# A change to a kernel

A Trainium2 kernel in Tile. Each change is traced through the code before it is run; then its result is given, and at the end why.

## The inputs

From the reference program:

~~~python
D_MODEL = 1024
BATCH = 1
SEQ = 256
DEPTH = 2
MLA_HEADS = 8
MLA_NOPE_DIM = 64
MLA_ROPE_DIM = 32
MLA_V_DIM = 64
MLA_Q_LORA = 256
MLA_KV_LORA = 128
ROPE_THETA = 10000.0
FOX_HEADS = 8
FOX_HEAD_DIM = 64
Q_BLOCK = 128
D_FF = 3584
N_EXPERTS = 8
TOP_K = 2
RMS_EPS = 1e-6
MLA_WIDTH = MLA_HEADS * MLA_V_DIM
FOX_WIDTH = FOX_HEADS * FOX_HEAD_DIM
MLA_QK_DIM = MLA_NOPE_DIM + MLA_ROPE_DIM
IN_WIDTHS = (MLA_Q_LORA, MLA_KV_LORA, MLA_ROPE_DIM, FOX_WIDTH, FOX_WIDTH, FOX_WIDTH, FOX_HEADS, D_MODEL, D_MODEL)
IN_COLS = sum(IN_WIDTHS)
N_DENSE = (DEPTH + 1) // 2
N_MOE = DEPTH // 2
kernel_name = "hybrid_mla_fox_gated_moe_adaln"
_drawn_inputs = setup_inputs
def setup_inputs(seed: int = 0) -> dict:
    key = jax.random.key(seed)
    ks = iter(jax.random.split(key, 40))
    def nrm(shape, scale):
        return jax.random.normal(next(ks), shape, jnp.float32) * scale
    def gain(shape):
        return 1.0 + nrm(shape, 0.02)
    x = nrm((BATCH, SEQ, D_MODEL), 1.0)
    c = nrm((BATCH, D_MODEL), 1.0)
    offsets = jax.random.randint(next(ks), (BATCH, 1), 0, 2048, dtype=jnp.int32)
    positions = offsets + jnp.arange(SEQ, dtype=jnp.int32)[None, :]
    return {
        "x": x,
        "c": c,
        "positions": positions,
        "ada_w": nrm((DEPTH, 2, D_MODEL, 3 * D_MODEL), 0.5 * D_MODEL ** -0.5),
        "ada_b": nrm((DEPTH, 2, 3 * D_MODEL), 0.02),
        "norm_mix_g": gain((DEPTH, D_MODEL)),
        "norm_ffn_g": gain((DEPTH, D_MODEL)),
        "w_in": nrm((DEPTH, D_MODEL, IN_COLS), D_MODEL ** -0.5),
        "b_forget": jax.random.uniform(next(ks), (DEPTH, FOX_HEADS), jnp.float32, 1.0, 4.0),
        "q_norm_g": gain((DEPTH, MLA_Q_LORA)),
        "w_uq": nrm((DEPTH, MLA_Q_LORA, MLA_HEADS * MLA_QK_DIM), MLA_Q_LORA ** -0.5),
        "kv_norm_g": gain((DEPTH, MLA_KV_LORA)),
        "w_ukv": nrm((DEPTH, MLA_KV_LORA, MLA_HEADS * (MLA_NOPE_DIM + MLA_V_DIM)), MLA_KV_LORA ** -0.5),
        "w_branch_mla": nrm((DEPTH, MLA_WIDTH, D_MODEL), MLA_WIDTH ** -0.5),
        "w_branch_fox": nrm((DEPTH, FOX_WIDTH, D_MODEL), FOX_WIDTH ** -0.5),
        "w_out": nrm((DEPTH, D_MODEL, D_MODEL), D_MODEL ** -0.5),
        "dense_w_gate": nrm((N_DENSE, D_MODEL, D_FF), D_MODEL ** -0.5),
        "dense_w_up": nrm((N_DENSE, D_MODEL, D_FF), D_MODEL ** -0.5),
        "dense_w_down": nrm((N_DENSE, D_FF, D_MODEL), D_FF ** -0.5),
        "moe_w_router": nrm((N_MOE, D_MODEL, N_EXPERTS), D_MODEL ** -0.5),
        "moe_w_gate": nrm((N_MOE, N_EXPERTS, D_MODEL, D_FF), D_MODEL ** -0.5),
        "moe_w_up": nrm((N_MOE, N_EXPERTS, D_MODEL, D_FF), D_MODEL ** -0.5),
        "moe_w_down": nrm((N_MOE, N_EXPERTS, D_FF, D_MODEL), D_FF ** -0.5),
        "final_norm_g": gain((D_MODEL,)),
    }
def setup_inputs(seed=0):
    import zlib
    import numpy as np
    out = dict(_drawn_inputs(seed))
    spreads = {}
    factors = {'norm_mix_g': 8.0,
     'norm_ffn_g': 3.563,
     'q_norm_g': 8.0,
     'kv_norm_g': 8.0,
     'final_norm_g': 2.908}
    for name, (base, spread) in spreads.items():
        noise = np.random.default_rng([zlib.crc32(name.encode()), seed]).standard_normal(out[name].shape)
        drawn = base * np.exp(spread * noise) if base else spread * noise
        out[name] = __import__('jax').numpy.asarray(drawn.astype(out[name].dtype))
    for name, factor in factors.items():
        out[name] = (out[name] * factor).astype(out[name].dtype)
    return out
~~~

## The kernel

This version passes the check below. Parts that the changes do not touch are left out, as marked.

~~~python
from contextlib import ExitStack, contextmanager
import concourse.bass as bass
import concourse.tile as tile
from concourse import mybir
from concourse._compat import with_exitstack
F32 = mybir.dt.float32
F32R = mybir.dt.float32r
BF16 = mybir.dt.bfloat16
I32 = mybir.dt.int32
AF = mybir.ActivationFunctionType
OP = mybir.AluOpType
AX = mybir.AxisListType
P = 128
D = 1024
KT = D // P
# ... lines 16 to 21 left out
NE = 8
# ... lines 23 to 63 left out
):
# ... lines 65 to 67 left out
    wp = ctx.enter_context(tc.tile_pool(name="wp", bufs=1))
    sm = ctx.enter_context(tc.tile_pool(name="sm", bufs=2))
    ps = ctx.enter_context(tc.tile_pool(name="ps", bufs=1, space=PSUM))
    dr = ctx.enter_context(tc.tile_pool(name="dr", bufs=1, space=bass.MemoryType.DRAM))
    def pA():
        return ps.tile([P, 512], F32, tag="A", name="pA", bufs=4)
    def pB():
        return ps.tile([P, 512], F32, tag="B", name="pB", bufs=4)
# ... lines 76 to 95 left out
    class Stream:
        def __init__(self):
# ... lines 98 to 104 left out
            self.slots = [(wp, "raw", RAW_BUFS)] * RAW_BUFS
# ... lines 106 to 117 left out
        def dma(self, once=None):
# ... lines 119 to 122 left out
            ch["once"] = once is not None
            pool, tag, bufs = once or self.slots[self.turn % len(self.slots)]
            self.turn += once is None
            t = pool.tile([P, 2048], F32, tag=tag, name="raw", bufs=bufs)
# ... lines 127 to 137 left out
        def widen(self, pool, n, once):
            self.dma((once, "once", 1))
            k = self.turn % len(self.slots)
            more = [(pool, "rawx", n)] * n + [(wp, t, HL_BUFS) for t in ("hi", "lo") for _ in range(HL_BUFS)]
            self.slots = more + self.slots[k:] + self.slots[:k]
            self.turn = 0
            for _ in more:
                self.dma()
        def raw(self):
            self.nr += 1
            return self.raws[self.nr - 1]["tile"]
        def refill(self, n):
            for ch in self.raws[self.nr - n:self.nr]:
                if not ch["once"]:
                    self.dma()
        def step(self, after=None):
            with ExitStack() as order:
                for ins in self.gates if after is None else after:
                    order.enter_context(tc.issue_after(ins))
                rest = self.step_()
            if after is not None:
# ... lines 159 to 163 left out
        def step_(self):
            ch, it, last = self.items[self.ni]
            self.ni += 1
            raw = ch["tile"]
            if isinstance(it, Work):
                it.fn(raw)
            else:
                hi = wp.tile([P, 2048], F32R, tag="hi", name="hi", bufs=HL_BUFS)
                lo = wp.tile([P, 2048], F32R, tag="lo", name="lo", bufs=HL_BUFS)
                if it.zero is not None:
                    nc.gpsimd.memset(it.zero(hi).bitcast(F32), 0.0)
                    nc.gpsimd.memset(it.zero(lo).bitcast(F32), 0.0)
                for dst, src in it.parts:
                    act(dst(hi), src(raw), AF.Copy)
                self.out.append((hi, lo))
            def rest():
                if not isinstance(it, Work):
                    for dst, src in it.parts:
                        tt(dst(lo), src(raw), dst(hi), op=OP.subtract)
# ... lines 183 to 197 left out
        def late_pe(self):
            for h in self.held:
                h[2] = pA()
                h[3](h[2], h[0])
        def late_dve(self):
            for a, take, p, _ in self.held:
                take(p)
            self.held = []
        def pop(self):
            self.run_deferred()
            self.popped += 1
            while len(self.out) < self.popped + HL_BUFS - 1 and self.ni < len(self.items):
                self.step()
            return self.out[self.popped - 1]
    W = Stream()
    full = lambda n=2048: (lambda t: t[:, :n])
    grid = lambda n, k=KT, a=0, b=None: (
        lambda t: t[:, :k * n].rearrange("p (k f) -> p k f", f=n)[:, :, a:n if b is None else b])
    rows = lambda w: w.rearrange("(k p) f -> p k f", p=P)
    def chunk_ws(w, a, n=256):
        W.chunk([(grid(n, w.shape[0] // P), rows(w[:, a:a + n]))], [Unit([(full(w.shape[0] // P * n),) * 2])])
    def chunk_wm(w, a):
        for h in range(2):
            W.chunk([(grid(512, 4), rows(w[512 * h:512 * h + 512, a:a + 512]))], [Unit([(full(),) * 2])])
    def chunk_rows(w, r):
        for h in range(2):
            W.chunk([(grid(D, 2), rows(w[r + 256 * h:r + 256 * h + 256, :]))], [Unit([(full(),) * 2])])
    def chunk_block(e, a, w, k):
        for r in range(0, D, k * P):
            for m in (moe_w_gate, moe_w_up):
                W.chunk([(grid(2 * w, k), rows(m[0, e][r:r + k * P, a:a + 2 * w]))], [])
    def chunk_down(e, a, w, k):
        for r in range(a, a + 2 * w, 2 * P):
            W.chunk([(grid(D, 2), rows(moe_w_down[0, e][r:r + 2 * P, :]))], [])
    def chunk_in_a(l):
        chunk_ws(w_in[l], 0)
        raw_a = lambda a, b: grid(160, KT, a, b)
        raw_f = lambda t: t[:, KT * 160:KT * 168].rearrange("p (k f) -> p k f", f=8)
        dst = lambda a, b: grid(256, KT, a, b)
# ... lines 237 to 239 left out
        W.chunk([(raw_a(0, 160), rows(w_in[l][:, 256:416])), (raw_f, rows(w_in[l][:, 1952:1960]))],
                [Unit(parts, zero=dst(136, 160))])
    def chunk_lora(l):
        raw_q = lambda a, b: (lambda t: t[:, :1536].rearrange("p (k h f) -> p k h f", k=2, h=H)[:, :, :, a:b])
        dst = lambda a, b: (lambda t: t[:].rearrange("p (k h f) -> p k h f", k=2, h=H)[:, :, :, a:b])
        W.chunk([(grid(768, 2), rows(w_uq[l]))],
                [Unit([(dst(0, 96), raw_q(0, 96)), (dst(96, 112), raw_q(80, 96)), (dst(112, 128), raw_q(64, 80))])])
        W.chunk([(full(1024), w_ukv[l])],
                [Unit([(lambda t, b=b: t[:, b * 512:b * 512 + 512].rearrange("p (h f) -> p h f", f=HD),
                        grid(P, H, b * HD, b * HD + HD)) for b in range(2)])])
    def chunk_ada(l, i, j, fn):
        for h in range(2):
            W.chunk([(grid(512, 4), rows(ada_w[l, i][512 * h:512 * h + 512, j * 512:j * 512 + 512]))],
                    [Work(lambda raw, h=h: fn(raw, h))])
# ... lines 254 to 289 left out
    pt = pA()
    nc.tensor.transpose(pt[:, 0:8], cr, ident[:8, :8])
    sc = cst.tile([P, KT], F32, name="sc")
    act(sc, pt[:, 0:8], AF.Silu)
    mod = [[cst.tile([P, 24], F32, name=f"mod{l}{i}") for i in range(2)] for l in range(DEPTH)]
    gsc = [[cst.tile([P, KT], F32, name=f"gsc{l}{i}") for i in range(2)] for l in range(DEPTH)]
    gate_b = {}
    accs = {}
    def ada_acc(raw, h):
        w3 = grid(512, 4)(raw)
# ... lines 300 to 313 left out
    def ada_cols(l, i, j, a):
        p = pA()
# ... lines 316 to 325 left out
    def ada_first(l, i, j):
        def fn(raw, h):
            if h == 0:
                ada_acc(raw, h)
                return
            p = pA()
            w3 = grid(512, 4)(raw)
# ... lines 333 to 341 left out
    def ada_fn(l, i, j):
        def fn(raw, h):
            a = ada_acc(raw, h)
            if h == 1:
                W.defer(2, lambda: ada_cols(l, i, j, a))
        return fn
    def ada_bcast_fn(l, i, j):
        def fn(raw, h):
            a = ada_acc(raw, h)
# ... lines 351 to 353 left out
            if h == 1:
                W.hold(a, take, lambda p, a_: mm(p, ones, a_, start=True, stop=True))
# ... lines 356 to 402 left out
    STEPS = [(e + a, i) for e in range(0, NE, 2) for i in range(len(BLOCKS)) for a in range(2)]
# ... lines 404 to 409 left out
    W.prime()
# ... lines 411 to 419 left out
    def rope_tables(pool):
        ang = pool.tile([P, S], F32, tag="yh0", name="ang")
        kk = pool.tile([P, S], F32, tag="yl0", name="kk")
        nc.vector.tensor_copy(kk, posi)
        ts(ang, kk, invc, None, op0=OP.mult)
        ts(kk, ang, 1.0 / TWO_PI, None, op0=OP.mult)
        ts(kk, kk, MAGIC, None, op0=OP.add)
        ts(kk, kk, -MAGIC, None, op0=OP.add)
        for cc in (C1, C2, C3):
            stt(ang, kk, -cc, ang, op0=OP.mult, op1=OP.add)
        ts(ang, ang, 3.1415925, -3.1415925, op0=OP.min, op1=OP.max)
        act(kk, ang, AF.Sin, scale=0.5)
        act(trig[:, 2, :], ang, AF.Sin)
        tt(kk, kk, kk, op=OP.mult)
        ts(trig[:, 0, :], kk, -2.0, 1.0, op0=OP.mult, op1=OP.add)
# ... lines 435 to 437 left out
    xT = xp.tile([P, KT, S], F32, tag="xT", name="xT")
    for g in range(4):
        p = pA()
# ... lines 441 to 446 left out
    sqr = wp.tile([P, 2048], F32R, tag="hi", name="hi", bufs=HL_BUFS)
# ... lines 448 to 453 left out
    class Sums:
# ... lines 455 to 458 left out
        def add(self, k):
            sq = sm.tile([P, S], F32, tag="sq", name="sq", bufs=3)
            self.sq_ins = act(sq, xT[:, k, :], AF.Square).ins
            if k in self.direct:
                if k == self.direct[-1] and self.t is not None and k - 1 in self.direct:
                    self.part(self.t, False, False)
                    self.t = None
                self.part(sq, k == self.direct[0], k == self.direct[-1] and self.t is None)
            elif self.t is None:
# ... lines 468 to 478 left out
    def warm(n):
        if n:
            p = pB()
            for _ in range(n):
                mm(p[:, 0:P], ones, ones, start=True, stop=True)
    def norm_of(sums, between=None, cols=True, first=None):
        if first is None:
            with in_order(ENG.PE):
                if sums.t is not None:
# ... lines 488 to 493 left out
        if between is not None:
# ... lines 495 to 534 left out
    def modulate(l, i, pss):
        _, r = norm_of(pss, W.late_pe) if isinstance(pss, Sums) else pss
        hh = hl.tile([P, KT, S], F32R, tag="hh", name="hh")
        hL = hl.tile([P, KT, S], F32R, tag="hl", name="hL")
# ... lines 539 to 542 left out
        with in_order(ENG.DVE, ENG.Activation):
            first(0)
            for k in range(KT):
                a = act(hh[:, k, :], us[k], AF.Identity, bias=mod[l][i][:, k:k + 1])
                if k + 1 < KT:
                    first(k + 1)
                v = stt(hL[:, k, :], us[k], mod[l][i][:, k:k + 1], hh[:, k, :], op0=OP.add, op1=OP.subtract)
                if k == (GK if l + i else GK0):
                    W.gates = [a.ins, v.ins]
        W.late_dve()
# ... lines 553 to 561 left out
    def unit_ws(o, u, xh, xl, kts=KT, n=256, m0=0):
# ... lines 563 to 568 left out
    def two_ws(hh, hL):
        u = [W.pop() for _ in range(2)]
        p = [pA() for _ in range(2)]
        for k in range(KT):
            for i in range(2):
                h3, l3 = [a[:].rearrange("p (k f) -> p k f", f=256) for a in u[i]]
                for m in range(2):
                    f = slice(m * P, m * P + P)
                    ws3(p[i][:, m * S:m * S + S], h3[:, k, f], l3[:, k, f], hh[:, k, :], hL[:, k, :],
                        k == 0 and m == 0, k == KT - 1 and m == 1, skip_group_check=True)
        return p
    def mixer(l, pss, router=None):
        with tc.tile_pool(name=f"me{l}", bufs=1, reuse_waits="tile") as me, \
# ... lines 582 to 609 left out
            def f_proj(dst, half, scale):
                p = pA()
                unit_ws(p, W.pop(), hh, hL)
# ... lines 613 to 639 left out
            uq = W.pop()
            qh = uq[0][:].rearrange("p (k h f) -> p k h f", k=2, h=H)
            ql = uq[1][:].rearrange("p (k h f) -> p k h f", k=2, h=H)
            for h2 in range(4):
                p = pA()
# ... lines 645 to 652 left out
            ukv = W.pop()
            for g in range(2):
                p = pA()
# ... lines 656 to 664 left out
            for t in range(NT):
                p = pA()
# ... lines 667 to 679 left out
            def att_s(j):
                b, g = divmod(j, H // 2)
                ps_ = [pB() for _ in range(2)]
# ... lines 683 to 721 left out
            def att_v(j):
                b, g = divmod(j, H // 2)
                v = (vm, vf)[b]
                p = pA()
                two = [(64 * a, slice(128 * g + 64 * a, 128 * g + 64 * a + 64), st.pop(2 * j + a)) for a in range(2)]
                for o, f, pt_ in two:
                    mm(p[o:o + 64, 0:S], v[:, 0, f], pt_[:, 0:S], start=True, stop=False)
                for o, f, pt_ in two:
# ... lines 730 to 732 left out
            def filler():
                pv = [pA() for _ in range(NT)]
                for half in range(2):
                    u = W.pop()
                    for t in range(NT):
                        for k in range(4):
                            kk2 = 4 * half + k
                            wm3(pv[t], u[0][:, k * 512:k * 512 + 512], u[1][:, k * 512:k * 512 + 512],
                                hh[:, kk2, t * P:t * P + P], hL[:, kk2, t * P:t * P + P], kk2 == 0, kk2 == KT - 1)
# ... lines 742 to 745 left out
                for g in range(8):
                    p = pA()
                    unit_ws(p, W.pop(), hh, hL)
                    if g % 4 == 0:
                        sg[g // 4] = mx.tile([P, KT, S], F32, tag=("qT", "kT")[g // 4], name="sg")
# ... lines 751 to 762 left out
            for _ in fill:
# ... lines 764 to 766 left out
            mh = hl.tile([P, KT, S], F32R, tag="hh", name="mh")
            ml = hl.tile([P, KT, S], F32R, tag="hl", name="ml")
            for half in range(2):
                pp = []
                for b in range(2):
                    u = W.pop()
                    for g in range(2):
                        p = pA()
# ... lines 775 to 786 left out
            for g in range(4):
                p = pA()
                unit_ws(p, W.pop(), mh, ml)
                for a in range(2):
# ... lines 791 to 794 left out
                    if router is not None and m < 6:
                        router(m)
            return pss
    def dense(pss):
        with tc.tile_pool(name="ff", bufs=2, reuse_waits="tile") as fp:
            hh, hL = modulate(0, 1, pss)
            yp = [pB() for _ in range(4)]
            def down(prev, u, first, last):
                ah, al = prev
                h3 = u[0][:].rearrange("p (a f) -> p a f", f=D)
                l3 = u[1][:].rearrange("p (a f) -> p a f", f=D)
                for a in range(2):
                    for m in range(KT):
# ... lines 808 to 813 left out
            for i in range(14):
                if i == 0:
                    pg, pu = two_ws(hh, hL)
                else:
                    pg, pu = pA(), pA()
                    unit_ws(pg, W.pop(), hh, hL)
                sl = fp.tile([P, 512], F32, tag="sl", name="sl")
                act(sl, pg, AF.Silu)
                if i > 0:
                    unit_ws(pu, W.pop(), hh, hL)
                tt(sl, sl, pu, op=OP.mult)
                ah = fp.tile([P, 2, S], F32R, tag="ah", name="ah", bufs=4)
                al = fp.tile([P, 2, S], F32R, tag="al", name="al", bufs=4)
                sl3 = sl[:].rearrange("p (a s) -> p a s", a=2)
                act(ah, sl3, AF.Copy)
                tt(al, sl3, ah, op=OP.subtract)
                q.append((ah, al))
                if (i >= 2 and i % 2 == 0) or i == 13:
                    for _ in range(2):
                        down(q.pop(0), W.pop(), nd == 0, nd == 13)
                        nd += 1
            pss2 = Sums((1, 3, 5, 7))
            for m in range(KT):
                stt(xT[:, m, :], yp[m // 2][:, (m % 2) * S:(m % 2) * S + S], mod[0][1][:, 16 + m:17 + m], xT[:, m, :],
                    op0=OP.mult, op1=OP.add)
                pss2.add(m)
            return pss2
    def moe(l, pss):
        with tc.tile_pool(name="mo", bufs=1, reuse_waits="tile") as mo, \
                tc.tile_pool(name="mv", bufs=2, reuse_waits="tile") as mv, \
                tc.tile_pool(name="rx", bufs=1, reuse_waits="tile") as rx, ExitStack() as late:
            once = tc.tile_pool(name="once", bufs=1, reuse_waits="tile")
            W.widen(rx, RAWX_BUFS, once.__enter__())
            mt = None
            h1 = mo.tile([P, NT, D], F32R, tag="h1", name="h1")
            h2 = mo.tile([P, NT, D], F32R, tag="h2", name="h2")
            XG = {}
            OHM = {}
            def onehot(e):
                oh = mv.tile([P, NT, 2 * P], F32R, tag="oh", name="oh", bufs=1)
                for t in range(NT):
                    for a in range(2):
                        ts(oh[:, t, a * P:a * P + P], slot, rank[:, t, e + a:e + a + 1], None, op0=OP.is_equal)
                OHM[e] = oh
            def modulated(p, xg, k, n):
                g_, s_ = gsc[l][1][:, k:k + 1], mod[l][1][:, k:k + 1]
                if k in MD:
                    ts(xg[:, k, 0:n], p, g_, s_, op0=OP.mult, op1=OP.add)
                else:
                    act(xg[:, k, 0:n], p, AF.Identity, scale=g_, bias=s_)
            def gather(e, ks=range(KT), bank=pB):
                oh = OHM[e]
                if e not in XG:
                    XG[e] = mv.tile([P, KT, 2 * P], F32, tag="xg", name="xg", bufs=1)
                for k in ks:
                    p = bank()
                    n = 0
                    for hp in (h1, h2):
                        for t in range(NT):
                            mm(p[:, 0:S], hp[:, t, k * P:k * P + P], oh[:, t, :], start=(n == 0), stop=(n == 3))
                            n += 1
                    modulated(p[:, 0:S], XG[e], k, S)
            cPE, cAD = {}, {}
            def count(e):
                load = lambda *engines: nc.values_load(cnt[0:1, e:e + 1], engines=list(engines), min_val=0, max_val=S)
                cPE[e] = load(ENG.PE)
                cAD[e] = load(ENG.Activation, ENG.DVE)
            def more(cs, e, fn):
                with tc.If(cs[e] > S0):
                    with in_order(ENG.PE):
                        fn(0)
                        with tc.If(cs[e] > S0 + SG):
                            with in_order(ENG.PE):
                                fn(1)
            def unit(st, ahead=()):
                e, w, nk, (G, U) = st["e"], st["w"], st["nk"], st["p"][:2]
                xg, o = XG[e - e % 2], (e % 2) * P
                two = [W.raw() for _ in range(2)]
                for kk in range(nk):
                    k = st["k"]
                    for raw, bank in zip(two, (G, U)):
                        for c in range(2):
                            w0 = (2 * kk + c) * w
                            mm(bank[64 * c:64 * c + 64, 0:w], xg[:, k, o:o + S0], raw[:, w0:w0 + w],
                               start=k == 0, stop=k == KT - 1)
                    st["raw"].append((k, kk, two))
# ... lines 900 to 917 stand in the diff
                                q = 64 * (m ^ g) + 32 * c
# ... lines 919 to 925 stand in the diff
                e, w, p = st["e"], st["w"], st["p"]
                sl = sm.tile([P, 512], F32, tag="acc", name="sl")
                act(sl[:, 0:w], p[0][:, 0:w], AF.Silu)
                tt(sl[:, 0:w], sl[:, 0:w], p[1][:, 0:w], op=OP.mult)
                st["sl"] = sl
            def gated_more(st):
                e, w, p = st["e"], st["w"], st["p"]
                sg = sm.tile([P, 512], F32, tag="acc", name="sg")
                def fn(g):
                    a, b = slice(64 * g, 64 * g + 64), slice(64 - 64 * g, 128 - 64 * g)
                    act(sg[b, 0:w], p[2 + g][a, 0:w], AF.Silu)
                    tt(am[e % 2][a, 0:w], sg[b, 0:w], p[2 + g][b, 0:w], op=OP.mult)
                more(cAD, e, fn)
            def trans(st):
                n = st["w"] // P
                p = pA()
                for k in range(n):
                    nc.tensor.transpose(p[:, k * P:k * P + P], st["sl"][:, k * P:k * P + P], ident)
                at = mt.tile([P, 512], F32, tag="at", name="at")[:].rearrange("p (a s) -> p a s", s=P)
                nc.scalar.copy(at[:, 0:n, :], p[:, 0:n * P].rearrange("p (a s) -> p a s", s=P))
                st["at"] = at
            def turn_more(st):
                for k in range(st["w"] // P):
                    nc.tensor.transpose(st["pm"][:, k * P:k * P + P], am[st["e"] % 2][:, k * P:k * P + P], ident)
            def copy_more(st):
                n = st["w"] // P
                with tc.If(cAD[st["e"]] > S0):
                    nc.scalar.copy(atm[:, 0:n, :], st["pm"][:, 0:n * P].rearrange("p (a s) -> p a s", s=P))
            Y = {}
            def down(st, first, last, ahead=()):
                e, n, at = st["e"], st["w"] // P, st["at"]
                if first:
                    Y[e] = [pB() for _ in range(2)]
                y, ym = Y[e]
                todo = []
                for h in range(n):
                    raw = W.raw()
                    for i in range(2):
                        c, f = divmod(2 * h + i, n)
                        a, z = first and h == i == 0, last and h == n - 1 and i == 1
                        for d in range(2):
                            mm(y[64 * d:64 * d + 64, :], at[:, f, 64 * c:64 * c + 64],
                               raw[:, i * D + 512 * d:i * D + 512 * d + 512], start=a, stop=z)
                        todo.append((raw, i, c, f, a, z))
                    if h < len(ahead):
                        ahead[h]()
                def fn(g):
                    for raw, i, c, f, a, z in todo:
                        for d in range(4):
                            mm(ym[32 * d:32 * d + 32, S * g:S * g + S],
                               atm[:, f, 64 * g + 32 * c:64 * g + 32 * c + 32],
                               raw[:, i * D + S * d:i * D + S * d + S], start=a and g == 0, stop=z,
                               skip_group_check=True)
                more(cPE, e, fn)
                W.refill(n)
            xp_ = {}
            def split1(t, g):
                act(h1[:, t, g * 512:g * 512 + 512], xp_[t, g], AF.Copy, scale=rc[:, t:t + 1])
            def split2(t, g):
                o = slice(g * 512, g * 512 + 512)
                stt(h2[:, t, o], xp_[t, g], rc[:, t:t + 1], h1[:, t, o], op0=OP.mult, op1=OP.subtract)
            def between():
                for k in (6, 7):
                    router(k)
                lgs = sm.tile([P, S], F32, tag="u", name="lgs", bufs=2)
                nc.scalar.copy(lgs[0:8], pl[0:8, 0:S])
                for t in range(NT):
                    for g in range(2):
                        p = pA()
                        for k in range(4):
                            nc.tensor.transpose(p[:, k * P:k * P + P], xT[:, 4 * g + k, t * P:t * P + P], ident)
                        xp_[t, g] = p
                    nc.tensor.transpose(pt[:, 8 * t:8 * t + 8], lgs[0:8, t * P:t * P + P], ident[:8, :8])
            pl = rl[0]
            pt = pl[:, S:S + 24]
            L = mo.tile([P, NT, NE], F32, tag="L", name="L")
            with in_order(ENG.PE, ENG.Activation, ENG.DVE):
                rc, pm = norm_of(pss, between, cols=False)
                for t in range(NT):
                    stt(L[:, t, :], pt[:, 8 * t:8 * t + 8], rc[:, t:t + 1], tb, op0=OP.mult, op1=OP.add)
                order = [(t, g) for g in range(2) for t in range(NT)]
                for o in order:
                    split1(*o)
                x2 = xp.tile([P, NT, D], F32, tag="xT", name="x2")
                def keep(t, g):
                    nc.scalar.copy(x2[:, t, g * 512:g * 512 + 512], xp_[t, g])
                finish, weigh = routing(mo, L, pm)
                split2(0, 0)
                keep(0, 0)
                finish()
                onehot(0)
                for o in order[1:]:
                    split2(*o)
                keep(*order[1])
                gather(0, range(4))
                st = block(0, BLOCKS[0])
                unit(st, [lambda k=k: gather(0, (k,)) for k in range(4, KT)])
                for o in order[2:]:
                    keep(*o)
            am = [mv.tile([P, 512], F32, tag="am", name="am") for _ in range(2)]
            for a in am:
                nc.gpsimd.memset(a, 0.0)
            yv = mv.tile([P, D], F32, tag="yv", name="yv", bufs=1)
            nc.gpsimd.memset(yv[S0:P, :], 0.0)
            OHT = {}
            def onehot_t(e, dt=F32R):
                oh = OHM[e - e % 2]
                a = e % 2
                p = pA()
                for t in range(NT):
                    mm(p[:, t * P:t * P + P], oh[:, t, a * P:a * P + P], idr, start=True, stop=True)
                o = mt.tile([P, S], dt, tag="oht", name="oht")
                nc.scalar.copy(o, p[:, 0:S])
                OHT[e] = o
            def scatter(e, o, g, *vs):
                f = slice(g * 512, g * 512 + 512)
                for t in range(NT):
                    p = pA()
                    for n, v in enumerate(vs):
                        mm(p, o[:, t * P:t * P + P], v, start=n == 0, stop=n == len(vs) - 1)
                    stt(x2[:, t, f], p, comb[:, t, e:e + 1], x2[:, t, f], op0=OP.mult, op1=OP.add)
            def rows_of(e):
                y, ym = Y.pop(e)
                for d in range(2):
                    a, f = slice(64 * d, 64 * d + 64), slice(512 * d, 512 * d + 512)
                    tt(yv[0:S0, f], y[a, :], gate_b["g"][a, f], op=OP.mult)
                def fn(g):
                    for d in range(4):
                        a, f = slice(32 * d, 32 * d + 32), slice(S * d, S * d + S)
                        tt(yv[S0 + SG * g:S0 + SG * g + SG, f], ym[a, S * g:S * g + S], gate_b["g"][a, f], op=OP.mult)
                more(cAD, e, fn)
            def rows_split(g):
                f = slice(g * 512, g * 512 + 512)
                yh = mv.tile([P, 512], F32R, tag="yh", name="yh", bufs=1)
                yl = mv.tile([P, 512], F32R, tag="yl", name="yl", bufs=1)
# ... lines 1061 to 1067 stand in the diff
                copy_more(st)
            done = []
            with in_order(ENG.PE):
                count(0)
                for n, (e, i) in enumerate(STEPS):
# ... lines 1073 to 1083 stand in the diff
                        scatter(er, OHT[er], 0, *vs)
                        vs = rows_split(1)
# ... lines 1086 to 1101 stand in the diff
                        mt = late.enter_context(tc.tile_pool(name="mt", bufs=2, reuse_waits="tile"))
                        atm = mt.tile([P, 4, P], F32, tag="atm", name="atm", bufs=1)
                    if n == 1:
                        weigh()
                    ahead = []
                    if i == len(BLOCKS) - 1 and e % 2 == 1 and e + 1 < NE:
                        onehot(e + 1)
                        ahead = [lambda k=k: gather(e + 1, (k, k + 1), pA) for k in range(0, KT, 2)]
                    if prev is not None:
                        down(prev, i == 1, i == 0, ahead)
                    if i == 2:
                        onehot_t(e, F32R if e + 1 < NE else F32)
                    if n > 0:
                        trans(st)
                    if rows is not None:
                        scatter(er, OHT.pop(er), 1, *vs)
                    done.append(st)
                    if i == 0 and n > 1:
                        rows_of(e - 2)
                        vs = rows_split(0)
# ... lines 1122 to 1128 stand in the diff
                        vs = rows_split(g) if e < NE - 1 else (yv[:, g * 512:g * 512 + 512],)
                        scatter(e, OHT[e], g, *vs)
            overflow(mo, mv, mt, h1, h2, modulated, scatter, yv)
            fs = mo.tile([P, NT, 4], F32, tag="fs", name="fs")
            junk = [mt.tile([P, 512], F32, tag="at", name="junk") for _ in range(2)]
            h = [slice(g * 512, g * 512 + 512) for g in range(2)]
            with in_order(ENG.DVE, ENG.Activation):
                act(fs[:, 0, 3:4], x2[:, 0, 0:1], AF.Sqrt, scale=0.0, bias=ones[:, 0:1])
                act(junk[0], x2[:, 0, h[0]], AF.Square, accum_out=fs[:, 0, 0:1])
                for t, g in ((1, 0), (1, 1), (0, 1)):
                    stt(junk[1], x2[:, t, h[g]], 1.0, x2[:, t, h[g]], op0=OP.mult, op1=OP.mult,
                        accum_out=fs[:, t, g:g + 1])
                tt(fs[:, :, 2], fs[:, :, 0], fs[:, :, 1], op=OP.add)
                act(fs[:, :, 2], fs[:, :, 2], AF.Sqrt, bias=epsc, scale=1.0 / D)
                tt(x2[:, 1, h[0]], x2[:, 1, h[0]], gfin[:, h[0]], op=OP.mult)
                nc.vector.reciprocal(fs[:, :, 3], fs[:, :, 2])
                stt(x2[:, 0, h[0]], x2[:, 0, h[0]], fs[:, 0, 3:4], gfin[:, h[0]], op0=OP.mult, op1=OP.mult)
                nc.sync.dma_start(out[0, 0:P, h[0]], x2[:, 0, h[0]])
                act(x2[:, 1, h[0]], x2[:, 1, h[0]], AF.Copy, scale=fs[:, 1, 3:4])
                nc.scalar.dma_start(out[0, P:2 * P, h[0]], x2[:, 1, h[0]])
                for t in range(NT):
                    stt(x2[:, t, h[1]], x2[:, t, h[1]], fs[:, t, 3:4], gfin[:, h[1]], op0=OP.mult, op1=OP.mult)
                    nc.sync.dma_start(out[0, t * P:t * P + P, h[1]], x2[:, t, h[1]])
    rank = cst.tile([P, NT, NE], F32, name="rank")
    comb = cst.tile([P, NT, NE], F32, name="comb")
    ovf = cst.tile([1, 1], I32, name="ovf")
    cnt = cst.tile([1, NE], I32, name="cnt")
    slot = cst.tile([P, P], F32, name="slot")
    nc.gpsimd.iota(slot, pattern=[[1, P]], base=0, channel_multiplier=0, allow_small_or_imprecise_dtypes=True)
    before = cst.tile([P, NT, NE, NE], F32, name="before")
    nc.gpsimd.iota(before, pattern=[[0, NT], [-1, NE], [1, NE]], base=0, channel_multiplier=0,
                   allow_small_or_imprecise_dtypes=True)
    ts(before, before, 0.0, 1.0, op0=OP.is_ge, op1=OP.add)
    idr = cst.tile([P, P], F32R, name="idr")
    nc.scalar.activation(idr, ident, AF.Copy)
    tri = cst.tile([P, P], BF16, name="tri")
    ts(tri, jp, 0.0, None, op0=OP.is_gt)
    onb = cst.tile([P, P], BF16, name="onb")
    nc.vector.memset(onb, 1.0)
    wr = cst.tile([P, KT, NE], F32, name="wr")
    tb = cst.tile([P, NE], F32, name="tb")
    gate_b["g"] = cst.tile([P, D], F32, name="gateb")
    gate_b["b"] = gate_b["g"]
    def routing(mo, L, p):
        tag = lambda n, w=NE, dt=F32: mo.tile([P, NT, w], dt, tag=n, name=n)
        four = lambda n: sm.tile([P, NT, NE, NE], F32, tag="sq", name=n, bufs=3)
        gt, ge = four("rgt"), four("rge")
        lo_ = L[:].rearrange("p t (o e) -> p t o e", o=1).to_broadcast([P, NT, NE, NE])
        le_ = L[:].rearrange("p t (e o) -> p t e o", o=1).to_broadcast([P, NT, NE, NE])
        tt(gt, lo_, le_, op=OP.is_gt)
        tt(ge, lo_, le_, op=OP.is_ge)
        tt(gt, gt, ge, op=OP.add)
        tt(gt, gt, before, op=OP.is_ge)
        n = tag("rn")
        nc.vector.tensor_reduce(n, gt, axis=AX.X, op=OP.add)
        msk = tag("msk", NE, BF16)
        ts(msk, n, 2.0, None, op0=OP.is_lt)
        mm(p[:, 0:8], tri, msk[:, 0, :], start=True, stop=True)
        mm(p[:, 8:16], onb, msk[:, 0, :], start=True, stop=False)
        mm(p[:, 8:16], tri, msk[:, 1, :], start=False, stop=True)
        mm(p[:, 16:24], onb, msk[:, 0, :], start=True, stop=False)
        mm(p[:, 16:24], onb, msk[:, 1, :], start=False, stop=True)
        a = tag("rd")
        most = mo.tile([P, 16], F32, tag="most", name="most")[:, 0:1]
        ts(a, msk, -1000.0, 1000.0, op0=OP.mult, op1=OP.add)
        def finish():
            tt(rank, a, p[:, 0:16].rearrange("p (t e) -> p t e", t=NT), op=OP.add)
            nc.vector.tensor_reduce(most, p[:, 16:24], axis=AX.X, op=OP.max)
            nc.vector.tensor_copy(cnt, p[0:1, 16:24])
        def weigh():
            m = tag("rm", 2)
            bc = lambda i: m[:, :, i:i + 1].to_broadcast([P, NT, NE])
            nc.vector.tensor_reduce(m[:, :, 0:1], L, axis=AX.X, op=OP.max)
            tt(comb, L, bc(0), op=OP.subtract)
            act(comb, comb, AF.Exp)
            tt(comb, comb, msk, op=OP.mult)
            nc.vector.tensor_reduce(m[:, :, 1:2], comb, axis=AX.X, op=OP.add)
            nc.vector.reciprocal(m[:, :, 1:2], m[:, :, 1:2])
            tt(comb, comb, bc(1), op=OP.mult)
            nc.vector.tensor_copy(ovf, most[0:1])
        return finish, weigh
    def overflow(mo, mv, mt, h1, h2, modulated, scatter, yv):
        most = nc.values_load(ovf[0:1, 0:1], min_val=0, max_val=S)
        with tc.If(most > P):
            with tc.For_i(0, NE, 1) as i:
# ... lines 1214 to 1216 left out
                def weights(src, k):
                    t = wp.tile([P, 2048], F32, tag="raw", name="raw", bufs=RAW_BUFS)
                    nc.sync.dma_start(t[:].rearrange("p (k f) -> p k f", k=k), rows(src))
                    return t
                oh = mv.tile([P, NT, 2 * P], F32R, tag="oh", name="oh", bufs=1)
# ... lines 1222 to 1225 left out
                xg = mv.tile([P, KT, 2 * P], F32, tag="xg", name="xg", bufs=1)
# ... lines 1227 to 1243 left out
                y = [pB() for _ in range(2)]
                for j in range(7):
                    gu = []
                    for w in (wg, wu):
                        p = pA()
                        for half in range(2):
                            u = weights(w[512 * half:512 * half + 512, j * 512:j * 512 + 512], 4)
                            for k in range(4):
                                kk2 = 4 * half + k
                                mm(p, xg[:, kk2, 0:P], u[:, k * 512:k * 512 + 512], start=kk2 == 0, stop=kk2 == KT - 1)
# ... lines 1254 to 1260 left out
                    at = mt.tile([P, 512], F32, tag="at", name="at")[:].rearrange("p (a s) -> p a s", s=P)
# ... lines 1262 to 1275 left out
                for tab in (rank, comb):
                    mvd = mo.tile([P, NT, NE], F32, tag="mvd", name="mvd")
                    nc.vector.tensor_copy(mvd[:, :, 0:NE - 1], tab[:, :, 1:NE])
                    nc.vector.tensor_copy(tab[:, :, 0:NE - 1], mvd[:, :, 0:NE - 1])
    pss = norm_of(None, first=xsum)
    for n in range(10):
        W.step()
        if n == 3:
            warm(WD)
        if n == 0:
            pt = pA()
            nc.tensor.transpose(pt[:, 0:128], prm, ident)
            nc.scalar.copy(prmc, pt[:, 0:128])
    pt = pA()
# ... lines 1290 to 1292 left out
    with tc.issue_after(W.gates[0]):
        nc.scalar.dma_start(wr, moe_w_router[0].rearrange("(k p) e -> p k e", p=P))
    with tc.issue_after(W.gates[0]):
# ... lines 1296 to 1298 left out
    def router(k):
        if k == 0:
            rl.append(pB())
            for n in range(KT):
                mm(rl[0][:, S + 16:S + 24], mod[1][1][:, n:n + 1].to_broadcast([P, P]), wr[:, n, :], start=(n == 0),
                   stop=(n == KT - 1))
# ... lines 1305 to 1307 left out
        mm(rl[0][0:8, 0:S], wr[:, k, :], u, start=(k == 0), stop=(k == KT - 1))
# ... lines 1309 to 1336 left out
~~~

## The check

Each version is built for the chip and then run in the instruction-level simulator with its race detector on. The run must end, and the outputs must be finite and agree with the reference within bounds. A version can fail by a data race, a semaphore race, a deadlock, NaN or inf, wrong values, a read of memory that it has not written, or a refusal by the build. The simulator fills memory that was never written with NaN and refuses most reads of bytes that still belong to an earlier tile. Tile gives a tile its slot at its first write; tiles of one tag take their slots in the order in which the code first writes them, while other ready work may be reordered; a deadlock over slots is found when the kernel is built.

## Change 1, to the kernel above

~~~diff
--- before.py
+++ after.py
@@ -900,18 +900,18 @@
                     st["k"] += 1
                     if kk < len(ahead):
                         ahead[kk]()
-            def units(st):
-                while st["k"] < KT:
+            def units(st, to=KT):
+                while st["k"] < to:
                     unit(st)
-            def units_more(st, old=None):
+            def units_more(st):
                 e, w = st["e"], st["w"]
                 xg, o = XG[e - e % 2], (e % 2) * P + S0
-                st["p"] += [pA() for _ in range(2)]
+                if len(st["p"]) == 2:
+                    st["p"] += [pA() for _ in range(2)]
+                todo, st["raw"] = st["raw"], []
                 def fn(g):
-                    if g == 0 and old is not None:
-                        turn_more(old)
                     H_ = st["p"][2 + g]
-                    for k, kk, two in st["raw"]:
+                    for k, kk, two in todo:
                         for m, raw in enumerate(two):
                             for c in range(2):
                                 w0 = (2 * kk + c) * w
@@ -919,7 +919,7 @@
                                 mm(H_[q:q + 32, 0:w], xg[:, k, o + SG * g:o + SG * g + SG], raw[:, w0:w0 + w],
                                    start=k == 0, stop=k == KT - 1)
                 more(cPE, e, fn)
-                W.refill(2 * KT // st["nk"])
+                W.refill(2 * len(todo) // st["nk"])
             def block(e, blk):
                 return {"e": e, "w": blk[1], "nk": blk[2], "k": 0, "p": [pA() for _ in range(2)], "raw": []}
             def gated_units(st):
@@ -1061,7 +1061,7 @@
                 nc.scalar.copy(yh, yv[:, f])
                 tt(yl, yv[:, f], yh, op=OP.subtract)
                 return yh, yl
-            def last_down(st):
+            def turns_more(st):
                 st["pm"] = pA()
                 with tc.If(cPE[st["e"]] > S0):
                     turn_more(st)
@@ -1073,11 +1073,13 @@
                     prev = done[n - 2] if n >= 2 else None
                     if n > 0:
                         st = block(e, BLOCKS[i])
-                    units(st)
+                    units(st, KT // 2 if i else KT)
                     if n == 0:
                         count(1)
                     if n == 1:
                         trans(done[0])
+                    if prev is not None:
+                        turns_more(prev)
                     rows = n - 1 if n > 2 and STEPS[n - 1][1] == 0 else None
                     if rows is not None:
                         er = STEPS[n - 1][0] - 2
@@ -1086,16 +1088,11 @@
                     if i == 1 and e % 2 == 1 and e + 1 < NE:
                         count(e + 1)
                         count(e + 2)
-                    old = prev if prev is not None and prev["e"] == e else None
-                    if prev is not None:
-                        if old is None:
-                            last_down(prev)
-                        else:
-                            prev["pm"] = pA()
-                    units_more(st, old)
+                    units_more(st)
+                    if i:
+                        units(st)
+                        units_more(st)
                     gated_units(st)
-                    if old is not None:
-                        copy_more(prev)
                     gated_more(st)
                     if n == 0:
                         once.__exit__(None, None, None)
@@ -1122,7 +1119,7 @@
                 gfin = rx.tile([P, 2048], F32, tag="rawx", name="gfin", bufs=RAWX_BUFS)[:, 0:D]
                 nc.scalar.dma_start(gfin, bcast_rows(final_norm_g, 1))
                 for e in (NE - 2, NE - 1):
-                    last_down(done[e - NE])
+                    turns_more(done[e - NE])
                     down(done[e - NE], False, True)
                     rows_of(e)
                     for g in range(2):
~~~

### Trace

1. The diff, in order.
- `units(st, to=KT)`: stops at a chosen k; touches G and U (two tag "A" banks), `XG`, raw tiles.
- `units_more(st)`: loses `old`; allocates the two H tiles only if `len(st["p"]) == 2`; takes `st["raw"]` into `todo` and empties it; refills `2 * len(todo) // nk` chunks.
- `last_down` becomes `turns_more`: tag "A" tile `pm`, then `atm`.
- The step loop: `units(st, KT // 2 if i else KT)`; `turns_more(prev)` moves ahead of the scatter for every `prev`; `units_more`, and for i > 0 a second `units` and `units_more`; the later `copy_more(prev)` goes.
- Tail: the call is renamed.

2. Loop split by hand. `STEPS` gives n=0 (0,0), n=1 (1,0), n=2 (0,1), n=3 (1,1), and so on, so `done[n - 2]` is the same expert's preceding block, or for i=0 the last block of expert e-2. `BLOCKS` is not printed. A raw tile holds 2048 columns and `grid(2 * w, k)` fills 2·w·nk of them, so w=512 goes with nk=2 and w=256 with nk=4 if the tile is full. For nk=2, `units(st, 4)` runs two units (k=0..3) and the second call two more (k=4..7). For nk=4 it would be one and one. Could a larger nk break it? With nk=8 the first call would reach k=8, the second would do nothing, `todo` would be empty, and `raws[nr-0:nr]` is empty. Each k is therefore consumed exactly once.

3. n=0: `st` comes from before the loop with one unit already run, so `st["raw"]` already holds entries. `units(st, KT)` appends the rest, `units_more` takes all eight, and `i` is 0, so no second call. `st["p"]` grows from 2 to 4 once. For i > 0 the first call grows it to 4 and the second finds length 4, so both halves use the same H tiles.

4. Is the H accumulation correct over two calls? Each stored k goes with its tuple, and `start=k == 0, stop=k == KT - 1` use that k. The first call has k=0..3 with the start at k=0, the second k=4..7 with the stop at k=7. The outputs are `H_[q:q + 32, 0:w]` with q = 64*(m^g)+32*c, four quadrants of 0, 32, 64 and 96. The Trainium skill's PSUM page says that a `first_mm` clears a bank on only the quadrants written, so each of the four starts clears its own quadrant. Between the calls `units(st)` writes G and U, which are separate tiles with banks of their own, and neither G nor U has a start there since k ≥ 4. H bits survive, and the sum is complete.

5. Could one call's `If` be taken and the other's not? Both test `cPE[e] > S0` and `> S0 + SG`; `count` loads cPE[e] for a new expert only (`count(e + 1)`, `count(e + 2)` at i=1 of an odd e), so the value is equal both times. H[1] is first written in the nested block and then continued in a later nested block; `ym` in `down` also carries a sum from one step's `If` into a later step's. `gated_more` reads H under the same thresholds from `cAD[e]`, loaded from the same `cnt` element. No unwritten H is read.

6. Tag "A" slots, 4 banks, at a middle step, n=10 (i=1, a=0). First-write order: G, U in `units`; `pm` in `turns_more`; two scatter tiles; H0, H1 in the first `units_more`. G and U now stay open through H's first half, so H0 and H1 need both other banks. Can those be held by something needing later PE work? `pm` is released by `copy_more`, which needs only the transposes before it and `atm` free of the previous step's `down`, already earlier on PE. The scatter tiles are released by `stt` into `x2`, which needs `x2` itself, `comb` and the matmuls. Earlier H tiles are released by the previous `gated_more`, and the trans tile by its scalar copy. None waits on this step's H. From the first H write to `gated_units` no `pA()` is called: the second `units` passes no `ahead`. Peak held is G, U, H0, H1 = 4, which fits, and no cycle forms.

7. At i=0 steps with a `prev` (n=8): G, U complete, `pm` written, copied and released, then H. `last_down` also ran transposes and copy back to back there; only its place against the scatter changes. At n=9 the scatter follows `pm` instead of preceding it; they share no tile apart from the slots, and each has an independent reader.

8. `am` timing: `turn_more` reads `am[e % 2]`, written by `gated_more(prev)` at n-2. Step n-1 uses the other parity, and `gated_more(st)` at n overwrites after the read in code order, so the dependence is a tracked write after read. Columns read are the w of prev. Both tiles were zeroed whole by `memset`, so partial writes leave no NaN.

9. `atm`: is it defined by the first use? `turns_more(prev)` needs n ≥ 2, while `atm` is set at n=0. `copy_more` writes `atm[:, 0:n, :]` for the width of prev before `down(prev)` reads those same columns. The preceding `down`, at step n-1, reads the old contents earlier in code order. At i=0 `cAD[e-2]` and `cPE[e-2]` are still in the dictionaries. The new early copy therefore neither destroys nor anticipates anything.

10. Engine neighbours. ACT now meets the `copy_more` branch before `gated_units`. It waits for PE transposes, which wait for `gated_more(prev)` two steps back. PE next waits for `pm` to clear only when it needs that bank for H. ACT does not wait for H before finishing the copy, so ACT and PE cannot lock each other. DVE joins the `cAD` branch and has the scatter's `stt` after it; the branch needs nothing from that scatter.

11. Refill counts. Each unit takes two raw tiles and appends nk entries, so `2 * len(todo) // nk` equals the tiles taken: 4 and 4 for nk=2 (two units each), and it would be 2 and 2 for a split block with nk=4. `raws[nr - n:nr]` names exactly those, as no other `raw()` call lies between; `down` takes its tiles later. Total refills are unchanged, and the most taken without refill falls from 8 to 4. New DMAs go into tags in turn order, replacing tiles whose G, U and H readers all come earlier in code. Is a refill able to overwrite a tile that the second half needs? The second half calls `W.raw()` for new chunks, and the first half's tiles are finished with, since `todo` is used up. The body of `dma` is partly left out, but its slot choice by `turn` is printed.

12. `xg` and `oh` each have one buffer: the next pair's `gather` runs inside `down`, after both `units_more` calls of that step, so the longer life of the operands still ends first. Operand kinds are unchanged: fp32 matmuls into PSUM, scalar copies out; no GpSimd access to PSUM appears.

13. Tail: `turns_more(done[e - NE])` for e=6 and 7 takes done[-2] and done[-1], defined under the new name. Neither printed text retains a `last_down` or a two-argument `units_more` call.

14. Weighing. The riskiest new access is H held open beside unfinished G and U, using all four "A" banks; it is closed by `turns_more` copying `pm` out before the first H write, and by the second `units(st)` allocating nothing. The split sum closes on the stored k and `len(st["p"]) == 2`. No fault was found; a residual risk lies in the unprinted `BLOCKS` and builder handling of the extra branches. The forecast is a pass.

Verdict before the run: it passes the check (chance of passing: 88 in 100).

### Result

The version passed the check. It also gave the right result on a Trainium2 chip.

## Why change 1 passed

A near version deadlocked:

~~~text
DeadlockException: Deadlock detected!
Tile oh_9064 (needed by I-9065, InstTensorScalarPtr from kernel.py::856) is waiting for a slot of tag 'oh' (without tag= or offset=, a tile's tag is its name) of pool 'mv' (bufs=1); all of that tag's slots are held by oh_7423.
Tile pA_7795 (needed by I-7814, BassTileConditionalBlock from kernel.py::882) is waiting for a slot of tag 'A' of pool 'ps' (bufs=4); only 2 of that tag's slots are held (by pA_7793, pA_7794), but this control-flow block can't start until as many are free as its body uses.
[cut]
~~~

From that version to this one (the hunks that bear on the fault; 2 others are left out):

~~~diff
--- before.py
+++ after.py
@@ -911,6 +911,4 @@
                 todo, st["raw"] = st["raw"], []
                 def fn(g):
-                    if g == 0 and old is not None:
-                        turn_more(old)
                     H_ = st["p"][2 + g]
                     for k, kk, two in todo:
@@ -1064,5 +1062,6 @@
                 tt(yl, yv[:, f], yh, op=OP.subtract)
                 return yh, yl
-            def last_down(st):
+            def turns_more(st):
+                st["pm"] = pA()
                 with tc.If(cPE[st["e"]] > S0):
                     turn_more(st)
@@ -1075,17 +1074,11 @@
                     if n > 0:
                         st = block(e, BLOCKS[i])
-                    old = prev if prev is not None and prev["e"] == e else None
-                    if prev is not None:
-                        prev["pm"] = pA()
-                    if i > 0:
-                        units(st, KT // 2)
-                        units_more(st, old)
-                        if old is not None:
-                            copy_more(prev)
-                    units(st)
+                    units(st, KT // 2 if i else KT)
                     if n == 0:
                         count(1)
                     if n == 1:
                         trans(done[0])
+                    if prev is not None:
+                        turns_more(prev)
                     rows = n - 1 if n > 2 and STEPS[n - 1][1] == 0 else None
                     if rows is not None:
@@ -1096,7 +1089,8 @@
                         count(e + 1)
                         count(e + 2)
-                    if prev is not None and old is None:
-                        last_down(prev)
                     units_more(st)
+                    if i:
+                        units(st)
+                        units_more(st)
                     gated_units(st)
                     gated_more(st)
~~~

The riskiest place is tag "A", `bufs=4`. At i > 0, G and U are half done when H starts, and `in_order(ENG.PE)` puts their second half behind H's block, so `gated_units` cannot free them first.

The near version called `turn_more(old)` inside that same block. Its body first wrote `pm`, H0 and H1: three slots beside two held, five against four. The message states the deciding rule: the block "can't start until as many are free as its body uses". It names pA_7793 and pA_7794 as the only holders, likely G and U; pA_7795, numbered next, is likely `pm`. The block waited for G or U, and both waited for work behind the block. The wait for `oh` likely followed from it.

The passing version gives `pm` its own block in `turns_more`, with `copy_more` after it, so three slots suffice there. H's block then needs two: 2 + 2 = 4. The second `units_more` takes none because of `if len(st["p"]) == 2`.

The kernel before the change also kept `turn_more(old)` in H's block. There `units(st)` had finished G and U first, so `gated_units` could read and release them without the block.

The trace in hindsight. The forecast was right, and step 6 decided it: G, U, H0 and H1 make exactly four, with `pm` copied out before. It did not name the rule as the message puts it, that a block "can't start until as many are free as its body uses", but its count meets it.

Step 10 is false in "PE next waits for `pm` to clear only when it needs that bank for H". At n=10 the scatter comes between: G, U, `pm` and the first scatter tile fill four, so the second may already wait for `pm`. This is harmless, since `copy_more` does not depend on the scatter.

Steps 2, 6 and 11 rested on `BLOCKS`, which is left out. The pass settles the doubt about the extra branches.

To carry over. When accumulators are left half done across a conditional block that later in-order work must finish, add the PSUM slots they hold to every slot the block's body first writes. For accumulators that the block itself does not use, as G and U here, the sum must fit the tag's `bufs` before the block can start.
